# A change to a kernel

A Trainium2 kernel in Tile. Each change is traced through the code before it is run; then its result is given, and at the end why.

## The inputs

From the reference program:

~~~python
D_MODEL = 1024
BATCH = 1
SEQ = 1024
DEPTH = 1
CHUNK = 64
Q_BLOCK = 128
PLE_DIM = 256
GDN_HEADS = 4
GDN_DK = 128
GDN_DV = 128
GDN_CONV = 4
MLA_HEADS = 4
MLA_NOPE = 128
MLA_ROPE = 64
MLA_V = 128
MLA_Q_LORA = 384
MLA_KV_LORA = 256
ROPE_THETA = 10000.0
D_FF = 2816
FFN_CONV = 3
ALPHA = (2.0 * DEPTH) ** 0.25
BETA = (8.0 * DEPTH) ** -0.25
NORM_EPS = 1e-6
GDN_QK = GDN_HEADS * GDN_DK
GDN_VW = GDN_HEADS * GDN_DV
D_IN = 2 * GDN_QK + 2 * GDN_VW + 2 * GDN_HEADS + MLA_Q_LORA + MLA_KV_LORA + MLA_ROPE
D_MIX = GDN_VW + MLA_HEADS * MLA_V
kernel_name = "hybrid_gdn_mla_convffn_deepnorm"
_drawn_inputs = setup_inputs
def setup_inputs(seed: int = 0) -> dict:
    key = jax.random.key(seed)
    ks = jax.random.split(key, 24)
    f32 = jnp.float32
    L = DEPTH
    def nrm(k, shape, scale):
        return jax.random.normal(k, shape, f32) * scale
    dt = jnp.exp(jax.random.uniform(ks[5], (L, GDN_HEADS), f32, math.log(1e-3), math.log(1e-1)))
    return {
        "x": nrm(ks[0], (BATCH, SEQ, D_MODEL), 1.0),
        "p": nrm(ks[1], (L, BATCH, SEQ, PLE_DIM), 1.0),
        "w_in": nrm(ks[2], (L, D_MODEL, D_IN), D_MODEL ** -0.5),
        "gdn_conv_w": nrm(ks[3], (L, GDN_CONV, 2 * GDN_QK + GDN_VW), GDN_CONV ** -0.5),
        "gdn_a_log": jnp.log(jax.random.uniform(ks[4], (L, GDN_HEADS), f32, 1.0, 16.0)),
        "gdn_dt_bias": dt + jnp.log(-jnp.expm1(-dt)),
        "gdn_norm_g": 1.0 + nrm(ks[6], (L, GDN_DV), 0.02),
        "mla_q_norm_g": 1.0 + nrm(ks[7], (L, MLA_Q_LORA), 0.02),
        "mla_w_q_up": nrm(ks[8], (L, MLA_Q_LORA, MLA_HEADS * (MLA_NOPE + MLA_ROPE)), MLA_Q_LORA ** -0.5),
        "mla_kv_norm_g": 1.0 + nrm(ks[9], (L, MLA_KV_LORA), 0.02),
        "mla_w_kv_up": nrm(ks[10], (L, MLA_KV_LORA, MLA_HEADS * (MLA_NOPE + MLA_V)), MLA_KV_LORA ** -0.5),
        "w_out": nrm(ks[11], (L, D_MIX, D_MODEL), BETA * D_MIX ** -0.5),
        "ln1_g": 1.0 + nrm(ks[12], (L, D_MODEL), 0.02),
        "ln1_b": nrm(ks[13], (L, D_MODEL), 0.02),
        "ffn_w_up": nrm(ks[14], (L, D_MODEL, 2 * D_FF), D_MODEL ** -0.5),
        "ffn_conv_w": nrm(ks[15], (L, FFN_CONV, 2 * D_FF), FFN_CONV ** -0.5),
        "ffn_conv_b": nrm(ks[16], (L, 2 * D_FF), 0.01),
        "ffn_w_down": nrm(ks[17], (L, D_FF, D_MODEL), BETA * D_FF ** -0.5),
        "ple_w_gate": nrm(ks[18], (L, D_MODEL, D_MODEL), D_MODEL ** -0.5),
        "ple_b_gate": nrm(ks[19], (L, D_MODEL), 0.01),
        "ple_w_proj": nrm(ks[20], (L, PLE_DIM, D_MODEL), BETA * PLE_DIM ** -0.5),
        "ln2_g": 1.0 + nrm(ks[21], (L, D_MODEL), 0.02),
        "ln2_b": nrm(ks[22], (L, D_MODEL), 0.02),
    }
def setup_inputs(seed=0):
    import zlib
    import numpy as np
    out = dict(_drawn_inputs(seed))
    spreads = {}
    factors = {'gdn_a_log': 2.87,
     'gdn_norm_g': 39.16,
     'mla_q_norm_g': 8.0,
     'mla_kv_norm_g': 8.0,
     'ln1_g': 2.844,
     'ln1_b': 2.722,
     'ffn_conv_b': 8.0,
     'ple_b_gate': 200.0,
     'ln2_g': 20.707,
     'ln2_b': 21.331}
    for name, (base, spread) in spreads.items():
        noise = np.random.default_rng([zlib.crc32(name.encode()), seed]).standard_normal(out[name].shape)
        drawn = base * np.exp(spread * noise) if base else spread * noise
        out[name] = __import__('jax').numpy.asarray(drawn.astype(out[name].dtype))
    for name, factor in factors.items():
        out[name] = (out[name] * factor).astype(out[name].dtype)
    return out
~~~

## The kernel

This version passes the check below.

~~~python
from contextlib import ExitStack
import numpy as np
import concourse.bass as bass
import concourse.tile as tile
from concourse import mybir
from concourse._compat import with_exitstack
F32 = mybir.dt.float32
F32R = mybir.dt.float32r
I32 = mybir.dt.int32
AF = mybir.ActivationFunctionType
ALU = mybir.AluOpType
AX = mybir.AxisListType
P = 128
SEQ = 1024
D = 1024
NH = 4
NTB = SEQ // P
NKT = D // P
D_FF = 2816
NFT = D_FF // P
O_Z = 1536
O_A = 2048
O_CQ = 2056
O_CKV = 2440
O_KR = 2696
ALPHA = 2.0 ** 0.25
EPS = 1e-6
BIG = 2.0 ** 100
SCALE = 192.0 ** -0.5
GROUP = 2
LAST = 4
def _constants():
    i = np.arange(P)
    ident = np.eye(P, dtype=np.float32)
    utri = (i[:, None] <= i[None, :]).astype(np.float32)
    trist = (i[:, None] > i[None, :]).astype(np.float32)
    mask = np.where(i[None, :] <= i[:, None], 0.0, -BIG).astype(np.float32)
    ones = np.ones((P, P), np.float32)
    mats = np.concatenate([ident, utri, trist, ones, mask], axis=1)
    inv = (10000.0 ** (-np.arange(0, 64, 2, dtype=np.float64) / 64.0)).astype(np.float32)
    ang = np.arange(SEQ, dtype=np.float32)[None, :] * inv[:, None]
    cos = np.cos(ang.astype(np.float64)).astype(np.float32)
    sin = np.sin(ang.astype(np.float64)).astype(np.float32)
    rope = np.stack([np.tile(cos, (4, 1)), np.tile(sin, (4, 1))])
    return np.ascontiguousarray(mats), np.ascontiguousarray(rope)
@with_exitstack
def hybrid_block_kernel(
    ctx: ExitStack,
    tc: tile.TileContext,
    x, p, w_in, gdn_conv_w, gdn_a_log, gdn_dt_bias, gdn_norm_g, mla_q_norm_g, mla_w_q_up,
    mla_kv_norm_g, mla_w_kv_up, w_out, ln1_g, ln1_b, ffn_w_up, ffn_conv_w, ffn_conv_b,
    ffn_w_down, ple_w_gate, ple_b_gate, ple_w_proj, ln2_g, ln2_b, c_mats, c_rope, out,
):
    nc = tc.nc
    xf, pf, of = x[0], p[0, 0], out[0]
    cpool = ctx.enter_context(tc.tile_pool(name="cpool", bufs=1))
    sb = ctx.enter_context(tc.tile_pool(name="sb", bufs=1))
    tiny = ctx.enter_context(tc.tile_pool(name="tiny", bufs=2))
    psum = ctx.enter_context(tc.tile_pool(name="psum", bufs=2, space=bass.MemoryType.PSUM))
    BUFS = {"s": 45, "gt": 16, "gp": 10, "raw": 3, "whi": 3, "wlo": 3}
    def sbuf(tag, shape, name, dt=F32):
        return sb.tile(shape, dt, tag=tag, bufs=BUFS[tag], name=name)
    def S(name, shape=None, dt=F32):
        return sbuf("s", shape or [P, 512], name, dt)
    def SR(name, shape=None):
        return S(name, shape, F32R)
    def H(name, shape=None, dt=F32):
        return sbuf("gt", shape or [P, 512], name, dt)
    def HR(name, shape=None):
        return H(name, shape, F32R)
    def A(name):
        return psum.tile([P, 1024], F32, tag="A", name=name)
    def B(name, shape=None):
        return psum.tile(shape or [P, 512], F32, tag="B", name=name)
    def G(name, shape=None):
        return psum.tile(shape or [P, 512], F32, tag="G", name=name)
    def T(name, n, dt=F32):
        return tiny.tile([P, n], dt, tag=name, name=name, bufs=1 if n >= 32 else 2)
    def f32(ap):
        return ap.bitcast(F32)
    def split_w(src, shape, name, sub=None):
        raw = sbuf("raw", shape, f"{name}_raw")
        if not isinstance(src, (list, tuple)):
            src = [(raw, src)]
        else:
            src = [(f(raw), s) for f, s in src]
        for d, s in src:
            nc.sync.dma_start(out=d, in_=s)
        hi = sbuf("whi", shape, f"{name}_hi", F32R)
        lo = sbuf("wlo", shape, f"{name}_lo", F32R)
        split(hi, lo, raw, sub)
        return hi, lo
    def split(hi, lo, src, sub=None):
        nc.scalar.copy(hi, src)
        (sub or nc.vector).tensor_tensor(lo, src, f32(hi), op=ALU.subtract)
    side, since = [], [0]
    def advance():
        since[0] = 0
        while side:
            since[0] = next(side[0], 0)
            if since[0]:
                break
            side.pop(0)
    def finish():
        while side:
            advance()
    def mm3(outs, nk, w_hi, w_lo, r_hi, r_lo):
        for i, o in enumerate(outs):
            for w, r, n in ((w_hi, r_hi, 0), (w_lo, r_hi, 1), (w_hi, r_lo, 2)):
                for k in range(nk):
                    nc.tensor.matmul(o, w(k), r(k, i), start=n == 0 and k == 0, stop=n == 2 and k == nk - 1)
                    since[0] -= 1
                    if side and since[0] <= 0:
                        advance()
    def rsqrt(y, v, n):
        t = T(f"rs_t{n}", n, I32)
        a = T(f"rs_a{n}", n)
        nc.vector.tensor_single_scalar(t, v.bitcast(I32), 1, op=ALU.logical_shift_right)
        nc.vector.tensor_scalar(y.bitcast(I32), t, -1.0, float(0x5F3759DF), op0=ALU.mult, op1=ALU.add)
        for _ in range(3):
            nc.vector.tensor_mul(a, v, y)
            nc.vector.scalar_tensor_tensor(a, a, -0.5, y, op0=ALU.mult, op1=ALU.mult)
            nc.vector.scalar_tensor_tensor(y, a, 1.5, y, op0=ALU.add, op1=ALU.mult)
    mats = cpool.tile([P, 5, P], F32, name="mats")
    nc.sync.dma_start(out=mats, in_=c_mats.rearrange("p (m c) -> p m c", c=P))
    ident, utri, trist, ones = (mats[:, i] for i in range(4))
    matr = cpool.tile([P, 3, P], F32R, name="matr")
    nc.vector.tensor_copy(matr[:, 0], ident)
    nc.vector.tensor_copy(matr[:, 1], utri)
    nc.vector.tensor_copy(matr[:, 2], mats[:, 4])
    identr, utrir, maskr = (matr[:, i] for i in range(3))
    gab = cpool.tile([P, 8], F32, name="gab")
    nc.gpsimd.dma_start(out=gab[:, 0:4], in_=gdn_dt_bias.partition_broadcast(P).rearrange("p o h -> p (o h)"))
    nc.gpsimd.dma_start(out=gab[:, 4:8], in_=gdn_a_log.partition_broadcast(P).rearrange("p o h -> p (o h)"))
    junk = cpool.tile([P, P], F32, name="junk")
    xh = [[None, None] for _ in range(NKT)]
    xl = [[None, None] for _ in range(NKT)]
    xr = []
    for t in range(NTB):
        y = sbuf("gp", [P, 1024], f"xr{t}")
        nc.sync.dma_start(out=y, in_=xf[t * P:(t + 1) * P])
        xr.append(y)
    for hf in range(2):
        for k in range(NKT):
            ps = (B, G)[k % 2](f"xT{hf}{k}")
            for t in range(4):
                nc.tensor.transpose(ps[:, t * P:(t + 1) * P], xr[hf * 4 + t][:, k * P:(k + 1) * P], ident)
            xh[k][hf], xl[k][hf] = SR(f"xh{k}{hf}"), SR(f"xl{k}{hf}")
            split(xh[k][hf], xl[k][hf], ps)
    w_in_v = w_in[0].rearrange("(k p) f -> p k f", p=P)
    def project(name, cols, m=P):
        src = []
        at = 0
        for c0, n in cols:
            src.append((lambda raw, at=at, n=n: raw[:, :, at:at + n], w_in_v[:, :, c0:c0 + n]))
            at += n
        hi, lo = split_w(src, [P, NKT, m], name)
        ps = A(name)
        mm3([ps[0:m, 0:512], ps[0:m, 512:1024]], NKT, lambda k: hi[:, k], lambda k: lo[:, k],
            lambda k, i: xh[k][i], lambda k, i: xl[k][i])
        return ps
    def conv_taps(dst, ps, taps, width):
        for i in range(1, width):
            for hf in range(2):
                lo_t = i if hf == 0 else 0
                d = dst[hf][:, lo_t:512]
                s = ps[:, hf * 512 + lo_t - i:hf * 512 + 512 - i]
                nc.vector.scalar_tensor_tensor(d, s, taps[i], d, op0=ALU.mult, op1=ALU.add)
    rows1 = S("rows1", [54, P])
    nc.sync.dma_start(out=rows1[0:48], in_=gdn_conv_w[0].rearrange("t (f p) -> (t f) p", p=P))
    nc.sync.dma_start(out=rows1[48:49], in_=gdn_norm_g)
    nc.sync.dma_start(out=rows1[49:52], in_=mla_q_norm_g[0].rearrange("(f p) -> f p", p=P))
    nc.sync.dma_start(out=rows1[52:54], in_=mla_kv_norm_g[0].rearrange("(f p) -> f p", p=P))
    pv = B("pv1", [P, 54])
    nc.tensor.transpose(pv, rows1, ident[0:54, 0:54])
    vec1 = cpool.tile([P, 54], F32, name="vec1")
    nc.vector.tensor_copy(vec1, pv)
    ps = project("w_rab", [(O_KR, 64), (O_A, 8)], 72)
    krr = [S("krr0", [64, 512]), S("krr1", [64, 512])]
    abT = [S("abT0", [8, 512]), S("abT1", [8, 512])]
    for hf in range(2):
        c = slice(hf * 512, hf * 512 + 512)
        nc.scalar.copy(abT[hf], ps[64:72, c])
        nc.scalar.copy(krr[hf], ps[0:64, c])
    abp = B("abp", [P, NTB, 8])
    for t in range(NTB):
        nc.tensor.transpose(abp[:, t], abT[t // 4][:, (t % 4) * P:(t % 4 + 1) * P], ident[0:8, 0:8])
    gs = cpool.tile([P, 11, NTB, NH], F32, name="gs")
    beta, nbe, egc, erev, etot, rq, g_t, tmp32, kss, br, bk = (gs[:, i] for i in range(11))
    xa = T("xa", NTB * NH).rearrange("p (t h) -> p t h", h=NH)
    ua = T("ua", NTB * NH).rearrange("p (t h) -> p t h", h=NH)
    za = T("za", NTB * NH).rearrange("p (t h) -> p t h", h=NH)
    z2 = T("z2", NTB * NH).rearrange("p (t h) -> p t h", h=NH)
    bexp = T("bexp", NTB * NH).rearrange("p (t h) -> p t h", h=NH)
    nc.scalar.activation(bexp, abp[:, :, 4:8], AF.Exp, scale=-1.0)
    nc.vector.tensor_scalar_add(bexp, bexp, 1.0)
    nc.vector.reciprocal(beta, bexp)
    nc.vector.tensor_tensor(xa, abp[:, :, 0:4], gab[:, None, 0:4].broadcast_to([P, NTB, NH]), op=ALU.add)
    nc.vector.scalar_tensor_tensor(ua, xa, -1.0, xa, op0=ALU.mult, op1=ALU.min)
    nc.scalar.activation(ua, ua, AF.Exp)
    nc.vector.tensor_scalar_add(za, ua, 2.0)
    nc.vector.reciprocal(za, za)
    nc.vector.tensor_mul(za, za, ua)
    nc.vector.tensor_mul(z2, za, za)
    nc.vector.tensor_scalar(tmp32, z2, 2.0 / 15.0, 2.0 / 13.0, op0=ALU.mult, op1=ALU.add)
    for c in (11.0, 9.0, 7.0, 5.0, 3.0, 1.0):
        nc.vector.tensor_mul(tmp32, tmp32, z2)
        nc.vector.tensor_scalar_add(tmp32, tmp32, 2.0 / c)
    nc.vector.tensor_mul(tmp32, tmp32, za)
    nc.vector.scalar_tensor_tensor(tmp32, xa, 0.0, tmp32, op0=ALU.max, op1=ALU.add)
    ea = T("ea", NH)
    nc.scalar.activation(ea, gab[:, 4:8], AF.Exp)
    nc.vector.scalar_tensor_tensor(g_t, tmp32, -1.0, ea[:, None, :].broadcast_to([P, NTB, NH]), op0=ALU.mult, op1=ALU.mult)
    g_hi = cpool.tile([P, NTB, NH], F32R, name="g_hi")
    g_lo = cpool.tile([P, NTB, NH], F32R, name="g_lo")
    nc.vector.tensor_copy(g_hi, g_t)
    nc.vector.tensor_sub(g_lo, g_t, f32(g_hi))
    cum = B("cum", [P, 3, NTB * NH])
    g_flat = g_t.rearrange("p t h -> p (t h)")
    nc.tensor.matmul(cum[:, 0], utri, g_flat, start=True, stop=True)
    nc.tensor.matmul(cum[:, 1], trist, g_flat, start=True, stop=True)
    nc.tensor.matmul(cum[:, 2], ones, g_flat, start=True, stop=True)
    nc.scalar.activation(gs[:, 2:5].rearrange("p a t h -> p a (t h)"), cum, AF.Exp)
    nc.vector.scalar_tensor_tensor(nbe, beta, -1.0, egc, op0=ALU.mult, op1=ALU.mult)
    kd_d = tc.dram_tile([NTB, P, 512], F32, name="kd_d")
    qv_d = tc.dram_tile([3, NH, P, SEQ], F32, name="qv_d")
    l_d = tc.dram_tile([NTB, NH, P * P], F32, name="l_d")
    tb_d = tc.dram_tile([P, 1024], F32, name="tb_d")
    ub_d = tc.dram_tile([P, 1024], F32, name="ub_d")
    def qkv_tile(f, name, y=None):
        ps = project(name, [(f * P, P)])
        y = y or [S(f"{name}_0"), S(f"{name}_1")]
        taps = [vec1[:, (3 - i) * 12 + f:(3 - i) * 12 + f + 1] for i in range(4)]
        for hf in range(2):
            nc.scalar.activation(y[hf], ps[:, hf * 512:hf * 512 + 512], AF.Identity, scale=taps[0])
        conv_taps(y, ps, taps, 4)
        for hf in range(2):
            nc.scalar.activation(y[hf], y[hf], AF.Silu)
        return y
    def heads(ap):
        return ap.rearrange("p (h c) -> p h c", c=P)
    def bc(col):
        return col.unsqueeze(2).broadcast_to([P, NH, P])
    def sumsq(dst, ps):
        for h in range(NH):
            nc.scalar.activation(junk, ps[:, h * P:(h + 1) * P], AF.Square, accum_out=dst[:, h:h + 1])
    hs = [slice(h * P, (h + 1) * P) for h in range(NH)]
    blk = [(t // 4, slice((t % 4) * P, (t % 4 + 1) * P)) for t in range(NTB)]
    et_d = tc.dram_tile([NTB, P, 512], F32, name="et_d")
    kt = []
    for h in range(NH):
        pair = sbuf("gp", [P, 2, 512], f"kt{h}")
        kt.append(qkv_tile(4 + h, f"k{h}", [pair[:, 0], pair[:, 1]]))
        kq = B(f"k_ss{h}", [P, NTB])
        for hf in range(2):
            y = S(f"kq{h}{hf}")
            nc.scalar.activation(y, kt[h][hf], AF.Square)
            for t in range(4):
                nc.tensor.matmul(kq[:, 4 * hf + t:4 * hf + t + 1], y[:, t * P:(t + 1) * P], ones[:, 0:1], start=True, stop=True)
        nc.vector.tensor_scalar_add(kss[:, :, h], kq, EPS)
    flat = lambda v: v.rearrange("p t h -> p (t h)")
    rsqrt(flat(br), flat(kss), NTB * NH)
    nc.vector.tensor_mul(bk, br, br)
    nc.vector.tensor_mul(br, br, beta)
    nc.vector.tensor_mul(nbe, nbe, bk)
    nc.vector.tensor_mul(bk, bk, beta)
    l_pairs = [sbuf("gp", [P, 2, 512], f"l{j}") for j in range(NTB // 2)]
    lms = [l_pairs[t // 2][:, t % 2] for t in range(NTB)]
    def decay(t):
        tp = B(f"tp{t}")
        nc.tensor.matmul(tp, identr, maskr.unsqueeze(1).broadcast_to([P, NH, P]), start=True, stop=False)
        for i, g_ in enumerate((g_hi, g_lo)):
            gg = HR(f"gg{t}{i}")
            nc.gpsimd.tensor_tensor(heads(gg), trist.unsqueeze(1).broadcast_to([P, NH, P]), bc(f32(g_[:, t])), op=ALU.mult)
            nc.tensor.matmul(tp, utrir, gg, start=False, stop=i == 1)
        ee = H(f"ee{t}")
        nc.scalar.activation(ee, tp, AF.Exp)
        return ee
    def key_products(t, ee):
        hf, c = blk[t]
        kkp = B(f"kk_ps{t}")
        for h in range(NH):
            nc.tensor.matmul(kkp[:, hs[h]], kt[h][hf][:, c], kt[h][hf][:, c], start=True, stop=True)
        lm = lms[t]
        for h in range(NH):
            nc.vector.scalar_tensor_tensor(lm[:, hs[h]], kkp[:, hs[h]], bk[:, t, h:h + 1], ee[:, hs[h]], op0=ALU.mult, op1=ALU.mult)
        nc.sync.dma_start(out=l_d[t].rearrange("h (p c) -> p h c", c=P), in_=heads(lm))
        ps = G(f"kt_ps{t}")
        for h in range(NH):
            nc.tensor.transpose(ps[:, hs[h]], kt[h][hf][:, c], ident)
        kd = H(f"kd{t}")
        for h in range(NH):
            nc.scalar.mul(kd[:, hs[h]], ps[:, hs[h]], erev[:, t, h:h + 1])
        nc.sync.dma_start(out=kd_d[t], in_=kd)
    def decay_out(t, ee):
        ep = G(f"etp{t}")
        for h in range(NH):
            nc.tensor.transpose(ep[:, hs[h]], ee[:, hs[h]], ident)
        et = H(f"et{t}")
        nc.scalar.copy(et, ep)
        nc.sync.dma_start(out=et_d[t], in_=et)
    def key_side():
        ees = {}
        for j in range(NTB + 2):
            if j < NTB:
                ees[j] = decay(j)
            yield 8
            if 1 <= j <= NTB:
                key_products(j - 1, ees[j - 1])
            if j >= 2:
                decay_out(j - 2, ees.pop(j - 2))
            yield 8
    whole = {}
    def solve():
        lb = sbuf("gp", [P, 32, 32], "lb")
        lv = l_d.rearrange("t h (i r c) -> i (t h) r c", i=4, c=P)
        for i in range(4):
            nc.sync.dma_start(out=lb[32 * i:32 * i + 32], in_=lv[i, :, :, 32 * i:32 * i + 32])
        tb_ = sbuf("gp", [P, 32, 32], "tb_")
        nc.gpsimd.memset(tb_, 0.0)
        nc.gpsimd.memset(tb_.rearrange("p r s -> p (r s)")[:, 0:1024:33], 1.0)
        for j in range(31):
            n, m = 31 - j, j + 1
            tv = H(f"sv_tmp{j}")[:, 0:n * m].rearrange("p (a b) -> p a b", b=m)
            nc.vector.tensor_tensor(tv, lb[:, m:, j:j + 1].broadcast_to([P, n, m]),
                                    tb_[:, j:j + 1, 0:m].broadcast_to([P, n, m]), op=ALU.mult)
            nc.vector.tensor_sub(tb_[:, m:, 0:m], tb_[:, m:, 0:m], tv)
        nc.sync.dma_start(out=tb_d.rearrange("(b i) f -> i b f", i=4), in_=tb_.rearrange("p r s -> p (r s)"))
        nc.vector.tensor_copy(lb, tb_.rearrange("p r s -> p s r"))
        nc.sync.dma_start(out=ub_d.rearrange("(b i) f -> i b f", i=4), in_=lb.rearrange("p r s -> p (r s)"))
        for name, d in (("tw", tb_d), ("uw", ub_d)):
            v = d.rearrange("(b i) (r s) -> (i r) b s", i=4, s=32)
            whole[name] = []
            for hf in range(2):
                y = S(f"{name}{hf}", [P, 16, 32])
                nc.sync.dma_start(out=y, in_=v[:, 16 * hf:16 * hf + 16])
                whole[name].append(y.rearrange("p (t h) s -> p t h s", h=NH))
        yield 216
    def inverse(j):
        u = l_pairs[j].rearrange("p t (h c) -> p t h c", c=P)
        tw, uw = (whole[n][j // 2][:, 2 * (j % 2):2 * (j % 2) + 2] for n in ("tw", "uw"))
        th = [(t, h) for t in range(2) for h in range(NH)]
        ti = H(f"ti{j}", [64, 2, NH, 64])
        nc.gpsimd.memset(ti[0:32, :, :, 32:64], 0.0)
        nc.gpsimd.tensor_copy(ti[0:32, :, :, 0:32], tw[0:32])
        nc.gpsimd.tensor_copy(ti[32:64, :, :, 32:64], tw[32:64])
        for i in range(2, 4):
            nc.gpsimd.tensor_copy(u[32 * i:32 * i + 32, :, :, 32 * i:32 * i + 32], uw[32 * i:32 * i + 32])
        pw = B(f"inv_w{j}", [96, 2, NH, 32])
        for t, h in th:
            nc.tensor.matmul(pw[0:32, t, h], u[32:64, t, h, 0:32], uw[32:64, t, h], start=True, stop=True)
            nc.tensor.matmul(pw[64:96, t, h], u[96:128, t, h, 64:96], uw[96:128, t, h], start=True, stop=True)
        nw = H(f"nw{j}", [96, 2, NH, 32])
        for i in (0, 64):
            nc.scalar.mul(nw[i:i + 32], pw[i:i + 32], -1.0)
        yield
        pu = G(f"inv_u{j}", [P, 2, NH, 64])
        for t, h in th:
            nc.tensor.matmul(pu[0:32, t, h, 0:32], tw[0:32, t, h], nw[0:32, t, h], start=True, stop=True)
            nc.tensor.matmul(pu[32:64, t, h, 32:64], nw[0:32, t, h], tw[0:32, t, h], start=True, stop=True)
            nc.tensor.matmul(pu[64:96, t, h, 0:32], tw[64:96, t, h], nw[64:96, t, h], start=True, stop=True)
        nc.vector.tensor_copy(u[64:96, :, :, 96:128], pu[64:96, :, :, 0:32])
        nc.vector.tensor_copy(ti[32:64, :, :, 0:32], pu[32:64, :, :, 32:64])
        nc.vector.tensor_copy(u[0:32, :, :, 32:64], pu[0:32, :, :, 0:32])
        nc.gpsimd.memset(u[96:128, :, :, 64:96], 0.0)
        yield
        pw2 = B(f"inv_w2{j}", [64, 2, NH, 64])
        for t, h in th:
            nc.tensor.matmul(pw2[:, t, h], u[64:128, t, h, 0:64], u[64:128, t, h, 64:128], start=True, stop=True)
        nw2 = H(f"nw2{j}", [64, 2, NH, 64])
        nc.scalar.mul(nw2, pw2, -1.0)
        nc.gpsimd.tensor_copy(u[0:32, :, :, 0:32], uw[0:32])
        nc.gpsimd.tensor_copy(u[32:64, :, :, 32:64], uw[32:64])
        nc.gpsimd.memset(u[32:64, :, :, 0:32], 0.0)
        nc.gpsimd.memset(u[64:128, :, :, 0:64], 0.0)
        yield
        pu2 = G(f"inv_u2{j}", [64, 2, NH, 64])
        for t, h in th:
            nc.tensor.matmul(pu2[:, t, h], ti[:, t, h], nw2[:, t, h], start=True, stop=True)
        nc.vector.tensor_copy(u[0:64, :, :, 64:128], pu2)
        yield
    def inverses():
        going = []
        for j in range(NTB // 2 + 3):
            if j < NTB // 2:
                going.append(inverse(j))
            for g in list(going):
                if next(g, "end") == "end":
                    going.remove(g)
            yield 16
    qv_v = qv_d.rearrange("a h p t -> a p h t")
    mix_d = tc.dram_tile([4, P, 4, 512], F32, name="mix_d")
    def load_chunk(name, a, t):
        y = H(f"{name}{t}")
        nc.sync.dma_start(out=heads(y), in_=qv_v[a, :, :, t * P:(t + 1) * P])
        return y
    loaded, ready, outs, stepped = {}, {}, {}, {}
    states = [None]
    def load(t):
        et, kd = H(f"etc{t}"), H(f"kdc{t}")
        nc.sync.dma_start(out=et, in_=et_d[t])
        nc.sync.dma_start(out=kd, in_=kd_d[t])
        loaded[t] = load_chunk("qc", 1, t), load_chunk("vc", 0, t), et, kd
    def before_q(t):
        hf, c = blk[t]
        qc, vc, et, kd = loaded[t]
        qk = B(f"qk_ps{t}")
        for h in range(NH):
            nc.tensor.matmul(qk[:, hs[h]], kt[h][hf][:, c], qc[:, hs[h]], start=True, stop=True)
        nc.vector.tensor_mul(et, qk, et)
        qp = B(f"qt_ps{t}")
        for h in range(NH):
            nc.tensor.transpose(qp[:, hs[h]], qc[:, hs[h]], ident)
        ss = T("q_ss", NH)
        sumsq(ss, qp)
        nc.vector.tensor_scalar(rq[:, t], ss, EPS, P * EPS, op0=ALU.add, op1=ALU.mult)
    def before_v(t):
        qc, vc, et, kd = loaded.pop(t)
        vp = B(f"v_ps{t}")
        for h in range(NH):
            nc.tensor.transpose(vp[:, hs[h]], vc[:, hs[h]], ident)
        r = H(f"r{t}")
        nc.vector.tensor_tensor(heads(r), heads(vp), bc(br[:, t]), op=ALU.mult)
        ready[t] = qc, et, r, kd
    def old_state(t):
        (hf, c), state, r = blk[t], states[t], ready[t][2]
        if state is None:
            return
        ks = G(f"ks_ps{t}")
        for h in range(NH):
            nc.tensor.matmul(ks[:, hs[h]], kt[h][hf][:, c], state[:, hs[h]], start=True, stop=True)
        for h in range(NH):
            nc.vector.scalar_tensor_tensor(r[:, hs[h]], ks[:, hs[h]], nbe[:, t, h:h + 1], r[:, hs[h]], op0=ALU.mult, op1=ALU.add)
    def new_values(t):
        qc, et, r, kd = ready.pop(t)
        vnp = G(f"vn_ps{t}")
        for h in range(NH):
            nc.tensor.matmul(vnp[:, hs[h]], lms[t][:, hs[h]], r[:, hs[h]], start=True, stop=True)
        vn = H(f"vn{t}")
        nc.scalar.copy(vn, vnp)
        stepped[t] = qc, et, kd, vn
    def new_state(t):
        qc, et, kd, vn = stepped[t]
        if t == NTB - 1:
            return
        sps = G(f"s_ps{t}")
        for h in range(NH):
            nc.tensor.matmul(sps[:, hs[h]], kd[:, hs[h]], vn[:, hs[h]], start=True, stop=True)
        new, state = H(f"state{t}"), states[t]
        if state is None:
            nc.vector.tensor_copy(new, sps)
        else:
            for h in range(NH):
                nc.vector.scalar_tensor_tensor(new[:, hs[h]], state[:, hs[h]], etot[:, t, h:h + 1], sps[:, hs[h]], op0=ALU.mult, op1=ALU.add)
        states.append(new)
    def chunk_out(t):
        qc, et, kd, vn = stepped.pop(t)
        state = states[t]
        o = H(f"o{t}")
        if state is not None:
            o1 = G(f"o1_ps{t}")
            for h in range(NH):
                nc.tensor.matmul(o1[:, hs[h]], qc[:, hs[h]], state[:, hs[h]], start=True, stop=True)
            for h in range(NH):
                nc.scalar.mul(o[:, hs[h]], o1[:, hs[h]], egc[:, t, h:h + 1])
        o2 = G(f"o2_ps{t}")
        for h in range(NH):
            nc.tensor.matmul(o2[:, hs[h]], et[:, hs[h]], vn[:, hs[h]], start=True, stop=True)
        if state is not None:
            nc.vector.tensor_add(o, o2, o)
        else:
            nc.vector.tensor_copy(o, o2)
        ms, f1, f2 = T("o_ms", NH), T("o_f1", NH), T("o_f2", NH)
        sumsq(ms, o)
        nc.vector.scalar_tensor_tensor(f1, ms, 1.0 / P, rq[:, t], op0=ALU.mult, op1=ALU.add)
        rsqrt(f2, f1, NH)
        nc.gpsimd.tensor_tensor(heads(o), heads(o), bc(f2), op=ALU.mult)
        outs[t] = o
    def mix_out(t):
        o = outs.pop(t)
        op = B(f"oT_ps{t}")
        for h in range(NH):
            nc.tensor.transpose(op[:, hs[h]], o[:, hs[h]], ident)
        zc = load_chunk("zc", 2, t)
        nc.vector.scalar_tensor_tensor(zc, op, vec1[:, 48:49], zc, op0=ALU.mult, op1=ALU.mult)
        nc.sync.dma_start(out=mix_d[t // 4, :, :, (t % 4) * P:(t % 4 + 1) * P], in_=heads(zc))
    def scan():
        def each(*steps):
            for f, t in steps:
                if 0 <= t < NTB:
                    f(t)
        each((load, 0), (load, 1))
        yield 12
        each((before_q, 0), (before_v, 0))
        yield 8
        for t in range(NTB + 2):
            each((old_state, t), (before_q, t + 1), (load, t + 2))
            yield 12
            each((new_values, t), (before_v, t + 1), (mix_out, t - 2))
            yield 10
            each((new_state, t), (chunk_out, t - 1))
            yield 10
    side += [key_side(), solve(), inverses(), scan()]
    for a, f0 in ((0, 8), (1, 0)):
        for h in range(NH):
            y = qkv_tile(f0 + h, f"vq{a}{h}")
            for hf in range(2):
                nc.sync.dma_start(out=qv_d[a, h, :, hf * 512:hf * 512 + 512], in_=y[hf])
    for h in range(NH):
        ps = project(f"z{h}", [(O_Z + h * P, P)])
        for hf in range(2):
            y = S(f"z{h}_{hf}")
            nc.scalar.activation(y, ps[:, hf * 512:hf * 512 + 512], AF.Silu)
            nc.sync.dma_start(out=qv_d[2, h, :, hf * 512:hf * 512 + 512], in_=y)
    def compress(name, col, n):
        raws, tot = [], None
        for f in range(n):
            ps = project(f"{name}{f}", [(col + f * P, P)])
            if f < 2:
                whole = sbuf("gp", [P, 2, 512], f"{name}{f}")
                raw = [whole[:, 0], whole[:, 1]]
            else:
                raw = [S(f"{name}{f}_0"), S(f"{name}{f}_1")]
            sq = [S(f"{name}q{f}_0"), S(f"{name}q{f}_1")]
            for hf in range(2):
                c = slice(hf * 512, hf * 512 + 512)
                nc.scalar.copy(raw[hf], ps[:, c])
                nc.scalar.activation(sq[hf], ps[:, c], AF.Square)
                if tot is not None:
                    nc.gpsimd.tensor_tensor(tot[hf], tot[hf], sq[hf], op=ALU.add)
            raws.append(raw)
            tot = tot or sq
            yield raws, tot
    def compress_norm(name, n, gcol, raws, tot):
        hi, lo = [[None, None] for _ in range(n)], [[None, None] for _ in range(n)]
        ss = A(f"{name}_ss")[:, 0:NTB]
        for t in range(NTB):
            nc.tensor.matmul(ss[:, t:t + 1], tot[t // 4][:, (t % 4) * P:(t % 4 + 1) * P], ones[:, 0:1], start=True, stop=True)
        v, rs = T("c_v", NTB), T("c_rs", NTB)
        nc.vector.tensor_scalar(v, ss, 1.0 / (n * P), EPS, op0=ALU.mult, op1=ALU.add)
        rsqrt(rs, v, NTB)
        rows = A(f"{name}_rs")
        for hf in range(2):
            c = slice(hf * 512, hf * 512 + 512)
            dg = tot[hf].rearrange("p (t c) -> p t c", c=P)
            nc.gpsimd.tensor_tensor(dg, ident.unsqueeze(1).broadcast_to([P, 4, P]),
                                    rs[:, hf * 4:hf * 4 + 4].unsqueeze(2).broadcast_to([P, 4, P]), op=ALU.mult)
            nc.tensor.matmul(rows[:, c], ones, tot[hf], start=True, stop=True)
            for f in range(n):
                y = raws[f][hf]
                nc.vector.scalar_tensor_tensor(y, y, vec1[:, gcol + f:gcol + f + 1], rows[:, c], op0=ALU.mult, op1=ALU.mult)
                hi[f][hf], lo[f][hf] = SR(f"{name}h{f}_{hf}"), SR(f"{name}l{f}_{hf}")
                split(hi[f][hf], lo[f][hf], y, nc.gpsimd)
        return hi, lo
    for got in compress("ckv", O_CKV, 2):
        pass
    ckh, ckl = compress_norm("ckv", 2, 52, *got)
    for got in compress("cq", O_CQ, 3):
        pass
    cqh, cql = compress_norm("cq", 3, 49, *got)
    cos, sin = [], []
    for hf in range(2):
        for lst, i in ((cos, 0), (sin, 1)):
            y = S(f"rope{i}{hf}")
            nc.sync.dma_start(out=y, in_=c_rope[i, :, hf * 512:hf * 512 + 512])
            lst.append(y)
    k_hh, k_ll = [], []
    for hf in range(2):
        c1, c2 = S(f"kc{hf}", [64, 512]), S(f"ks{hf}", [64, 512])
        y = krr[hf]
        nc.vector.tensor_mul(c1, y, cos[hf][0:64])
        nc.vector.tensor_mul(c2[0:32], y[32:64], sin[hf][32:64])
        nc.vector.tensor_mul(c2[32:64], y[0:32], sin[hf][0:32])
        nc.vector.tensor_sub(c1[0:32], c1[0:32], c2[0:32])
        nc.vector.tensor_add(c1[32:64], c1[32:64], c2[32:64])
        hh, ll = SR(f"k_hh{hf}"), SR(f"k_ll{hf}", [64, 512])
        split(hh[0:64], ll, c1)
        nc.sync.dma_start(out=f32(hh[64:128]), in_=f32(hh[0:64]))
        k_hh.append(hh)
        k_ll.append(ll)
    wq_v = mla_w_q_up[0].rearrange("(k p) (h c) -> p k h c", p=P, c=192)
    rps = []
    for i in range(2):
        hi, lo = split_w([(lambda raw, k=k: raw[:, k].rearrange("p (h c) -> p h c", c=32), wq_v[:, k, :, 128 + 32 * i:160 + 32 * i]) for k in range(3)],
                         [P, 3, P], f"wqr{i}", nc.gpsimd)
        ps = A(f"qr{i}")
        mm3([ps[:, 0:512], ps[:, 512:1024]], 3, lambda k: hi[:, k], lambda k: lo[:, k],
            lambda k, i_: cqh[k][i_], lambda k, i_: cql[k][i_])
        rps.append(ps)
    q_rot = [[None, None] for _ in range(NH)]
    for hf in range(2):
        c = slice(hf * 512, hf * 512 + 512)
        m = [S(f"qm{i}{hf}") for i in range(4)]
        nc.vector.tensor_mul(m[0], rps[0][:, c], cos[hf])
        nc.vector.tensor_mul(m[1], rps[1][:, c], sin[hf])
        nc.vector.tensor_mul(m[2], rps[0][:, c], sin[hf])
        nc.vector.tensor_mul(m[3], rps[1][:, c], cos[hf])
        nc.vector.tensor_sub(m[0], m[0], m[1])
        nc.vector.tensor_add(m[2], m[2], m[3])
        for h in range(NH):
            q_rot[h][hf] = SR(f"q_rot{h}_{hf}")
        for i in range(2):
            hi, lo = SR(f"qrh{i}{hf}"), SR(f"qrl{i}{hf}")
            split(hi, lo, m[2 * i], nc.gpsimd)
            for h in range(NH):
                nc.sync.dma_start(out=f32(q_rot[h][hf][32 * i:32 * i + 32]), in_=f32(hi[32 * h:32 * h + 32]))
                nc.sync.dma_start(out=f32(q_rot[h][hf][64 + 32 * i:96 + 32 * i]), in_=f32(lo[32 * h:32 * h + 32]))
    wkv_v = mla_w_kv_up[0].rearrange("(k p) (h c) -> p k h c", p=P, c=256)
    mm_d = tc.dram_tile([NH, P, 2, 512], F32, name="mm_d")
    values, keys, queries = {}, {}, {}
    def value_pair(h):
        wh, wl = split_w([(lambda raw, k=k: raw[:, k].rearrange("p (h c) -> p h c", c=P), wkv_v[:, k, h:h + 2, 128:256]) for k in range(2)],
                         [P, 2, 256], f"wv{h}", nc.gpsimd)
        values[h // 2] = []
        for t2 in range(NTB // 2):
            if t2 % 2 == 0:
                pa = A(f"v_{h}_{t2}").rearrange("p (a b c) -> p a b c", b=2, c=256)
            ps = pa[:, t2 % 2]
            for tt in range(2):
                t = 2 * t2 + tt
                c = slice((t % 4) * P, (t % 4 + 1) * P)
                mm3([ps[:, tt]], 2, lambda k: ckh[k][t // 4][:, c], lambda k: ckl[k][t // 4][:, c],
                    lambda k, i: wh[:, k], lambda k, i: wl[:, k])
            v = sbuf("gp", [P, 2, 2, 256], f"v{h}_{t2}", F32R)
            split(v[:, 0], v[:, 1], ps)
            values[h // 2].append(v)
    def up(name, src, nk, chi, clo):
        hi, lo = split_w(src, [P, nk, P], f"w{name}", nc.gpsimd)
        ps = A(name)
        mm3([ps[:, 0:512], ps[:, 512:1024]], nk, lambda k: hi[:, k], lambda k: lo[:, k],
            lambda k, i: chi[k][i], lambda k, i: clo[k][i])
        oh, ol = [], []
        for hf in range(2):
            a, b = SR(f"{name}h{hf}"), SR(f"{name}l{hf}")
            split(a, b, ps[:, hf * 512:hf * 512 + 512])
            oh.append(a)
            ol.append(b)
        return oh, ol
    def head_in(h):
        keys[h] = up(f"kn{h}", wkv_v[:, :, h, 0:128], 2, ckh, ckl)
        queries[h] = up(f"qn{h}", wq_v[:, :, h, 0:128], 3, cqh, cql)
    def scores(h, qq):
        (knh, knl), (qnh, qnl) = keys[h], queries[h]
        prob = []
        for qb in (2 * qq, 2 * qq + 1):
            nk = (qb + 1) * P
            qs = slice((qb % 4) * P, (qb % 4 + 1) * P)
            hf = qb // 4
            ps = A(f"s{h}_{qb}")
            for b in range((nk + 511) // 512):
                n = max(256, min(512, nk - 512 * b))
                o_ = ps[:, b * 512:b * 512 + n]
                nc.tensor.matmul(o_, qnh[hf][:, qs], knh[b][:, 0:n], start=True, stop=False)
                nc.tensor.matmul(o_, qnh[hf][:, qs], knl[b][:, 0:n], start=False, stop=False)
                nc.tensor.matmul(o_, qnl[hf][:, qs], knh[b][:, 0:n], start=False, stop=False)
                nc.tensor.matmul(o_, q_rot[h][hf][:, qs], k_hh[b][:, 0:n], start=False, stop=False)
                nc.tensor.matmul(o_, q_rot[h][hf][0:64, qs], k_ll[b][:, 0:n], start=False, stop=True)
            nc.vector.memset(ps[0:64, nk - 64:nk], -3.0e38)
            mx = T("mx", 1)
            nc.vector.tensor_reduce(mx, ps[:, 0:nk], axis=AX.X, op=ALU.max)
            nc.vector.tensor_scalar_mul(mx, mx, -SCALE)
            sm, rinv = T("sm", 1), T("rinv", 1)
            y = sbuf("gp", [P, 1024], f"p{h}_{qb}")
            nc.scalar.activation(y[:, 0:nk], ps[:, 0:nk], AF.Exp, bias=mx, scale=SCALE, accum_out=sm)
            nc.vector.reciprocal(rinv, sm)
            nc.vector.tensor_scalar_mul(y[:, 0:nk], y[:, 0:nk], rinv)
            prob.append(y)
        return prob
    def attend(h, qq, prob):
        pts = []
        for j2 in range(qq + 1):
            pt = G(f"pt{h}_{qq}_{j2}", [P, 2, 256])
            for jj in range(2):
                j = 2 * j2 + jj
                for qi in range(2):
                    d = pt[:, jj, qi * P:(qi + 1) * P]
                    if j > 2 * qq + qi:
                        nc.vector.memset(d, 0.0)
                    else:
                        nc.tensor.transpose(d, prob[qi][:, j * P:(j + 1) * P], ident)
            a, b = HR(f"pth{h}_{qq}_{j2}", [P, 2, 256]), HR(f"ptl{h}_{qq}_{j2}", [P, 2, 256])
            split(a, b, pt)
            pts.append((a, b))
        v = values[h // 2]
        vs = slice((h % 2) * P, (h % 2 + 1) * P)
        ov = B(f"ov{h}_{qq}", [P, 256])
        mm3([ov], 2 * qq + 2, lambda j: v[j // 2][:, 0, j % 2, vs], lambda j: v[j // 2][:, 1, j % 2, vs],
            lambda j, i: pts[j // 2][0][:, j % 2], lambda j, i: pts[j // 2][1][:, j % 2])
        y = H(f"ovs{h}_{qq}", [P, 256])
        nc.scalar.copy(y, ov)
        nc.sync.dma_start(out=mm_d[h, :, qq // 2, (qq % 2) * 256:(qq % 2) * 256 + 256], in_=y)
    value_pair(0)
    head_in(0)
    todo = None
    for h in range(NH):
        for qq in range(NTB // 2):
            prob = scores(h, qq)
            if side:
                advance()
            if todo is not None:
                attend(*todo)
            todo = (h, qq, prob)
            if qq == 1 and h < NH - 1:
                if h % 2 == 1:
                    value_pair(h + 1)
                head_in(h + 1)
    attend(*todo)
    def broadcast_row(name, src, tag):
        y = sbuf(tag, [P, 2, 512], name)
        nc.sync.dma_start(out=y, in_=src.rearrange("o (h c) -> o h c", c=512).partition_broadcast(P).rearrange("p o h c -> p (o h) c"))
        return y
    def split_wide(name, src, tag):
        raw = sbuf("raw", [P, 2, 512], f"{name}_raw")
        nc.sync.dma_start(out=raw, in_=src)
        if tag == "s":
            parts = [(SR(f"{name}h{i}"), SR(f"{name}l{i}")) for i in range(2)]
        else:
            hi, lo = sbuf(tag, [P, 2, 512], f"{name}h", F32R), sbuf(tag, [P, 2, 512], f"{name}l", F32R)
            parts = [(hi[:, i], lo[:, i]) for i in range(2)]
        for i in range(2):
            split(*parts[i], raw[:, i])
        return parts
    def layer_norm(r, g, b, final=False):
        st, mv, v, rs, nm = T("ln_st", 12), T("ln_mv", 2), T("ln_v", 1), T("ln_rs", 1), T("ln_nm", 1)
        for i in range(2):
            nc.vector.bn_stats(st[:, 6 * i:6 * i + 6], r[:, i])
        nc.vector.bn_aggr(mv, st)
        nc.vector.tensor_scalar_add(v, mv[:, 1:2], EPS)
        rsqrt(rs, v, 1)
        nc.vector.scalar_tensor_tensor(nm, mv[:, 0:1], -1.0, rs, op0=ALU.mult, op1=ALU.mult)
        if not final:
            nc.scalar.activation(r, r, AF.Identity, scale=rs, bias=nm)
            nc.vector.tensor_mul(r, r, g)
            nc.gpsimd.tensor_tensor(r, r, b, op=ALU.add)
            return
        nc.vector.tensor_scalar(r[:, 0], r[:, 0], mv[:, 0:1], rs, op0=ALU.subtract, op1=ALU.mult)
        nc.scalar.activation(r[:, 1], r[:, 1], AF.Identity, scale=rs, bias=nm)
        for i, e in enumerate((nc.vector, nc.gpsimd)):
            e.tensor_tensor(r[:, i], r[:, i], g[:, i], op=ALU.mult)
            e.tensor_tensor(r[:, i], r[:, i], b[:, i], op=ALU.add)
    w_out_v = w_out[0].rearrange("(k p) c -> p k c", p=P)
    wo = [[None, None] for _ in range(NKT)]
    for dh in range(2):
        for k2 in range(NKT // 2):
            res = split_wide(f"wo{dh}{k2}", w_out_v[:, 2 * k2:2 * k2 + 2, dh * 512:dh * 512 + 512], "s")
            for i in range(2):
                wo[2 * k2 + i][dh] = res[i]
    g1, b1 = broadcast_row("g1", ln1_g, "gp"), broadcast_row("b1", ln1_b, "gp")
    hT_h = [[None, None] for _ in range(NKT)]
    hT_l = [[None, None] for _ in range(NKT)]
    acc = []
    for t in range(NTB):
        hf, c = t // 4, slice((t % 4) * P, (t % 4 + 1) * P)
        mh, ml = split_w([(lambda raw: raw[:, 0:NH], mix_d[hf, :, :, c]),
                          (lambda raw: raw[:, NH:], mm_d[:, :, hf, c].rearrange("h p c -> p h c"))],
                         [P, NKT, P], f"mix{t}")
        xr = sbuf("raw", [P, 1024], f"xres{t}")
        nc.sync.dma_start(out=xr, in_=xf[t * P:(t + 1) * P])
        rt = sbuf("gp", [P, 2, 512], f"h{t}")
        r = [rt[:, 0], rt[:, 1]]
        for dh in range(2):
            ps = B(f"mixp{t}{dh}")
            mm3([ps], NKT, lambda k: mh[:, k], lambda k: ml[:, k],
                lambda k, i: wo[k][dh][0], lambda k, i: wo[k][dh][1])
            nc.vector.scalar_tensor_tensor(r[dh], xr[:, dh * 512:dh * 512 + 512], ALPHA, ps, op0=ALU.mult, op1=ALU.add)
        layer_norm(rt, g1, b1)
        acc.append(rt)
    for hf in range(2):
        for k in range(NKT):
            ps = G(f"hT{hf}{k}")
            for t in range(4):
                nc.tensor.transpose(ps[:, t * P:(t + 1) * P], acc[hf * 4 + t][:, k // 4, (k % 4) * P:(k % 4 + 1) * P], ident)
            hT_h[k][hf], hT_l[k][hf] = SR(f"hTh{k}{hf}"), SR(f"hTl{k}{hf}")
            split(hT_h[k][hf], hT_l[k][hf], ps)
    pT = [[None, None] for _ in range(2)]
    for hf in range(2):
        pr = sbuf("raw", [P, 4, 256], f"pr{hf}")
        nc.sync.dma_start(out=pr, in_=pf[hf * 512:hf * 512 + 512].rearrange("(t p) c -> p t c", p=P))
        for k in range(2):
            ps = B(f"pT{hf}{k}")
            for t in range(4):
                nc.tensor.transpose(ps[:, t * P:(t + 1) * P], pr[:, t, k * P:(k + 1) * P], ident)
            a, b = HR(f"pTh{hf}{k}"), HR(f"pTl{hf}{k}")
            split(a, b, ps)
            pT[k][hf] = (a, b)
    w_gate_v = ple_w_gate[0].rearrange("(k p) c -> p k c", p=P)
    w_proj_v = ple_w_proj[0].rearrange("(k p) c -> p k c", p=P)
    bg = broadcast_row("bg", ple_b_gate, "gp")
    for cq4 in range(4):
        c0 = cq4 * 256
        dh, cs = c0 // 512, slice(c0 % 512, c0 % 512 + 256)
        wpr, wph, wpl = S(f"wpr{cq4}", [P, 2, 256]), SR(f"wph{cq4}", [P, 2, 256]), SR(f"wpl{cq4}", [P, 2, 256])
        nc.sync.dma_start(out=wpr, in_=w_proj_v[:, :, c0:c0 + 256])
        split(wph, wpl, wpr)
        wg = [split_w(w_gate_v[:, 4 * i:4 * i + 4, c0:c0 + 256], [P, 4, 256], f"wg{cq4}{i}") for i in range(2)]
        for t in range(NTB):
            c, hf = slice((t % 4) * P, (t % 4 + 1) * P), t // 4
            gp = B(f"gp{cq4}{t}", [P, 256])
            mm3([gp], NKT, lambda k: hT_h[k][hf][:, c], lambda k: hT_l[k][hf][:, c],
                lambda k, i: wg[k // 4][0][:, k % 4], lambda k, i: wg[k // 4][1][:, k % 4])
            pp = G(f"pp{cq4}{t}", [P, 256])
            mm3([pp], 2, lambda k: pT[k][hf][0][:, c], lambda k: pT[k][hf][1][:, c],
                lambda k, i: wph[:, k], lambda k, i: wpl[:, k])
            y = S(f"gt{cq4}{t}", [P, 256])
            nc.vector.tensor_add(y, gp, bg[:, dh, cs])
            nc.scalar.activation(y, y, AF.Sigmoid)
            nc.vector.tensor_mul(y, pp, y)
            nc.vector.scalar_tensor_tensor(acc[t][:, dh, cs], acc[t][:, dh, cs], ALPHA, y, op0=ALU.mult, op1=ALU.add)
    vec2 = cpool.tile([P, 2 * 88], F32, name="vec2")
    cw_v = ffn_conv_w[0].rearrange("t (f p) -> t f p", p=P)
    cb_v = ffn_conv_b[0].rearrange("(f p) -> f p", p=P)
    for i, srcs in enumerate(((cw_v[0], cw_v[1]), (cw_v[2], cb_v))):
        rows2 = S(f"rows2{i}", [88, P])
        for j, s in enumerate(srcs):
            nc.sync.dma_start(out=rows2[44 * j:44 * j + 44], in_=s)
        pv = B(f"pv2{i}", [P, 88])
        nc.tensor.transpose(pv, rows2, ident[0:88, 0:88])
        nc.vector.tensor_copy(vec2[:, 88 * i:88 * i + 88], pv)
    w_up_v = ffn_w_up[0].rearrange("(k p) f -> p k f", p=P)
    def up_tile(f, name):
        hi, lo = split_w(w_up_v[:, :, f * P:(f + 1) * P], [P, NKT, P], name)
        ps = A(name)
        mm3([ps[:, 0:512], ps[:, 512:1024]], NKT, lambda k: hi[:, k], lambda k: lo[:, k],
            lambda k, i: hT_h[k][i], lambda k, i: hT_l[k][i])
        y = [S(f"{name}_0"), S(f"{name}_1")]
        taps = [vec2[:, (2 - i) * 44 + f:(2 - i) * 44 + f + 1] for i in range(3)]
        for hf in range(2):
            nc.scalar.activation(y[hf], ps[:, hf * 512:hf * 512 + 512], AF.Identity, scale=taps[0], bias=vec2[:, 132 + f:133 + f])
        conv_taps(y, ps, taps, 3)
        return y
    def down(group, gT, wd, last):
        for t in range(NTB):
            c, hf = slice((t % 4) * P, (t % 4 + 1) * P), t // 4
            for dh in range(2):
                ps = (B, G)[dh](f"dn{group}_{t}{dh}")
                mm3([ps], len(gT), lambda k: gT[k][hf][0][:, c], lambda k: gT[k][hf][1][:, c],
                    lambda k, i: wd[k][dh][0], lambda k, i: wd[k][dh][1])
                nc.vector.tensor_add(acc[t][:, dh], ps, acc[t][:, dh])
            if last:
                layer_norm(acc[t], g2, b2, t == NTB - 1)
                nc.sync.dma_start(out=of[t * P:(t + 1) * P], in_=acc[t].rearrange("p h c -> p (h c)"))
    g2 = b2 = None
    gT, wd = [], []
    for f in range(NFT):
        gate = up_tile(f, f"fg{f}")
        up_ = up_tile(NFT + f, f"fu{f}")
        parts = []
        for hf in range(2):
            nc.scalar.activation(gate[hf], gate[hf], AF.Silu)
            nc.vector.tensor_mul(up_[hf], up_[hf], gate[hf])
            a, b = HR(f"gTh{f}_{hf}"), HR(f"gTl{f}_{hf}")
            split(a, b, up_[hf])
            parts.append((a, b))
        gT.append(parts)
        src = ffn_w_down[0][f * P:(f + 1) * P, :].rearrange("p (h c) -> p h c", c=512)
        wd.append(split_wide(f"wd{f}", src, "gp" if f == NFT - LAST else "s"))
        last = f == NFT - 1
        if last:
            g2, b2 = broadcast_row("g2", ln2_g, "raw"), broadcast_row("b2", ln2_b, "raw")
        if last or f < NFT - LAST and len(gT) == GROUP:
            down(f, gT, wd, last)
            gT, wd = [], []
_INS = ["x", "p", "w_in", "gdn_conv_w", "gdn_a_log", "gdn_dt_bias", "gdn_norm_g", "mla_q_norm_g", "mla_w_q_up",
        "mla_kv_norm_g", "mla_w_kv_up", "w_out", "ln1_g", "ln1_b", "ffn_w_up", "ffn_conv_w", "ffn_conv_b",
        "ffn_w_down", "ple_w_gate", "ple_b_gate", "ple_w_proj", "ln2_g", "ln2_b"]
_OUTS = [((1, 1024, 1024), "float32")]
def kernel(**inputs):
    import concourse.bacc as _bacc
    from concourse.bass_utils import run_bass_kernel_spmd as _run
    nc = _bacc.Bacc("TRN2", target_bir_lowering=False, num_devices=1)
    arrays, args = {}, []
    mats, rope = _constants()
    given = [(name, np.ascontiguousarray(inputs[name])) for name in _INS]
    for name, a in given + [("c_mats", mats), ("c_rope", rope)]:
        arrays[f"in_{name}_dram"] = a
        args.append(nc.dram_tensor(f"in_{name}_dram", a.shape, mybir.dt.from_np(a.dtype), kind="ExternalInput").ap())
    for i, (shape, dtype) in enumerate(_OUTS):
        dt = mybir.dt.from_np(np.dtype(dtype))
        args.append(nc.dram_tensor(f"out_{i}_dram", shape, dt, kind="ExternalOutput").ap())
    with tile.TileContext(nc) as tc:
        hybrid_block_kernel(tc, *args)
    r = _run(nc, [arrays], core_ids=[0])
    got = tuple(r.results[0][f"out_{i}_dram"] for i in range(len(_OUTS)))
    return got[0]
~~~

## The check

Each version is built for the chip and then run in the instruction-level simulator with its race detector on. The run must end, and the outputs must be finite and agree with the reference within bounds. A version can fail by a data race, a semaphore race, a deadlock, NaN or inf, wrong values, a read of memory that it has not written, or a refusal by the build. The simulator fills memory that was never written with NaN and refuses most reads of bytes that still belong to an earlier tile. Tile gives a tile its slot at its first write; tiles of one tag take their slots in the order in which the code first writes them, while other ready work may be reordered; a deadlock over slots is found when the kernel is built.

## Change 1, to the kernel above

~~~diff
--- before.py
+++ after.py
@@ -319,7 +319,10 @@
         tb_ = sbuf("gp", [P, 32, 32], "tb_")
         nc.gpsimd.memset(tb_, 0.0)
         nc.gpsimd.memset(tb_.rearrange("p r s -> p (r s)")[:, 0:1024:33], 1.0)
+        yield 24
         for j in range(31):
+            if j % 3 == 2:
+                yield 10
             n, m = 31 - j, j + 1
             tv = H(f"sv_tmp{j}")[:, 0:n * m].rearrange("p (a b) -> p a b", b=m)
             nc.vector.tensor_tensor(tv, lb[:, m:, j:j + 1].broadcast_to([P, n, m]),
@@ -335,7 +338,7 @@
                 y = S(f"{name}{hf}", [P, 16, 32])
                 nc.sync.dma_start(out=y, in_=v[:, 16 * hf:16 * hf + 16])
                 whole[name].append(y.rearrange("p (t h) s -> p t h s", h=NH))
-        yield 216
+        yield 36
     def inverse(j):
         u = l_pairs[j].rearrange("p t (h c) -> p t h c", c=P)
         tw, uw = (whole[n][j // 2][:, 2 * (j % 2):2 * (j % 2) + 2] for n in ("tw", "uw"))
@@ -394,7 +397,7 @@
         y = H(f"{name}{t}")
         nc.sync.dma_start(out=heads(y), in_=qv_v[a, :, :, t * P:(t + 1) * P])
         return y
-    loaded, ready, outs, stepped = {}, {}, {}, {}
+    loaded, ready, outs, stepped, gated = {}, {}, {}, {}, []
     states = [None]
     def load(t):
         et, kd = H(f"etc{t}"), H(f"kdc{t}")
@@ -493,12 +496,17 @@
         yield 12
         each((before_q, 0), (before_v, 0))
         yield 8
-        for t in range(NTB + 2):
+        for t in range(NTB + 1):
             each((old_state, t), (before_q, t + 1), (load, t + 2))
             yield 12
-            each((new_values, t), (before_v, t + 1), (mix_out, t - 2))
+            each((new_values, t), (before_v, t + 1))
+            if gated and outs:
+                mix_out(min(outs))
             yield 10
             each((new_state, t), (chunk_out, t - 1))
+            yield 10
+        while outs:
+            mix_out(min(outs))
             yield 10
     side += [key_side(), solve(), inverses(), scan()]
     for a, f0 in ((0, 8), (1, 0)):
@@ -512,6 +520,7 @@
             y = S(f"z{h}_{hf}")
             nc.scalar.activation(y, ps[:, hf * 512:hf * 512 + 512], AF.Silu)
             nc.sync.dma_start(out=qv_d[2, h, :, hf * 512:hf * 512 + 512], in_=y)
+    gated.append(True)
     def compress(name, col, n):
         raws, tot = [], None
         for f in range(n):
~~~

### Trace

**Step 1. Hunks.**
- `solve`: `yield 24` before the loop, `yield 10` at each `j % 3 == 2`, and a last yield of 36 instead of 216. It touches tags "gp" (`lb`, `tb_`), "gt" (`sv_tmp`) and "s" (`tw`, `uw`).
- `gated`: a new list.
- `scan`: nine trips instead of ten. `mix_out` runs only `if gated and outs`, on `min(outs)`, and a tail drains `outs`. It touches "gt" tiles `o`, `zc`, PSUM tag B, and DRAM `qv_d[2]`, `mix_d`.
- `gated.append(True)` after the z loop.

**Step 2. Clock of the side work.** `mm3` counts matmuls; one `project` is 2·3·8 = 48. After `side +=`, the v and q projects take matmuls 1 to 384 and the z projects 385 to 576. `since[0]` is negative at first, so `key_side` begins at matmul 1. It has 20 yields of 8 and ends at 161. `solve` starts there: 24 leads to 185, and j = 2, 5, …, 29 give ten yields of 10, leading to 285. The last 36 leads to 321. `inverses` makes 7 yields of 16 and ends at 433, where `scan` starts. In the old version `scan` started at 161 + 216 + 112 = 489.

**Step 3. Do `lb` and `tb_` now collide in "gp"?** Live in that tag are four `kt`, four `l` pairs, `lb` and `tb_`, which is 10 of 10. The next first write is `ckv0`, after matmul 576. The solve is traced out at 285, so nothing new falls in between. `whole` gets its four "s" tiles at 285, and they are last read before 433. Closed by those counts.

**Step 4. Are q and v written before the loads?** `load(0)` is traced at 433. The last `qv_d[1]` DMA is traced after matmul 384, so it comes earlier in code and the dependency is tracked. For z, the last DMA into `qv_d[2]` comes after 576, and `gated.append(True)` follows it. Every `mix_out` in the trips therefore reads z already written, and the tail, which has no test, begins at 453 + 32·9 = 741, after 576. Closed by the `gated` test and the clock.

**Step 5. When does `mix_out` run?** From 433: 12, then 8, so trip t begins at 453 + 32t. The middle is at 465 + 32t and the end part at 475 + 32t. The middles of t = 2, 3, 4 are at 529, 561 and 593, and `gated` is set after 576. The first `mix_out` is thus at t = 4. `chunk_out(0)`, `(1)` and `(2)` run at the ends of t = 1, 2 and 3, so `o0` and `o1` are live at the start of trip 3. In the old order `mix_out(0)` came at t = 2 (489 + 20 + 64 + 12 = 585) and `mix_out(1)` at t = 3. Trips 4 to 8 and the tail cover all eight blocks: 0 to 4 in trips 4 to 8, and 5, 6, 7 in the tail. Nothing is lost there.

**Step 6. Does "gt" with 16 slots carry the extra `o` tiles?** Main code writes no "gt" tile at this stage. Live at the start of trip t = 3, each with a use still to come:
- `etc2`, `etc3`, `etc4`: 3 (`chunk_out(2)` is at the end of trip 3)
- `qc2`, `qc3`, `qc4`: 3
- `kdc3`, `kdc4`: 2
- `vc4`: 1, `r3`: 1, `vn2`: 1
- `state1` (`states[2]`, for `chunk_out(2)`) and `state2`: 2
- `o0`, `o1`: 2

The sum is 15. `load(5)` then first-writes `etc5`, `kdc5`, `qc5` and `vc5`, making 19.

**Step 7. What can be released before `vc5` gets its slot?** First writes of one tag keep code order, so `vn3`, `r4`, `state3` and `o2` all stand behind `vc5`.
- `r3`: the matmul into `vn_ps3` reads it last and needs no "gt" slot. It can go.
- `vc4`: the transposes into `v_ps4` read it last. It can go.
- `kdc3`: `new_state(3)` needs `vn3`. It is blocked.
- `etc2`, `qc2`, `vn2`, `state1`: their last readers write `o1_ps2` and `o2_ps2` in tag G, after `s_ps3` in that tag's order. `s_ps3` needs `vn3`, so these are blocked.
- `o0`, `o1`: their readers write `oT_ps0` and `oT_ps1` in tag B, after `qk_ps5`, `qt_ps5` and `v_ps5`. `v_ps5` reads `vc5`, so these are blocked.

19 − 2 = 17, and the tag has 16. `vc5` never gets a slot.

**Step 8. Does the same count wrongly condemn the old order?** There trip 3 starts with only `o1`, so the sum is 14 and with loads 18. `r3`, `vc4` and also `o1` can go, since `mix_out(1)` stands in the middle of that trip and its transposes need only a B slot beside `v_ps4`. That leaves 15. `vn3` makes 16, and `s_ps3` then releases `kdc3`. `o1_ps2` next releases `qc2` and `state1`, so `r4`, `zc` and the rest follow. The old order fits with little to spare, which agrees with its passing.

**Step 9. Could lookahead rescue trip 3 of the new order?** In trip 2 it can. After `load(4)` there are 18 − 2 = 16 live, and `vn2` needs one more. `before_q(4)` and `v_ps4` may be pulled forward, which releases `vc4`. In trip 3 `vc4` is already in the count of Step 7. The next lookahead is `qk_ps5` and `qt_ps5`. These work in place on `etc5` and keep `qc5`, so they free nothing, and `v_ps5` needs the blocked `vc5`. The question ends as a cycle: `vc5` waits for a slot, every slot's release waits for `vn3`, `r4` or `vc5`, and those stand at or behind `vc5` in the tag.

**Step 10. Remaining places.** `gated` is a list made before `scan` is called, and `outs` inside `scan` is the dict, since `mm3`'s parameter is local to it. `mix_d` would be fully written by about matmul 771, before the output projection. No new operand form appears.

**Step 11. Weighing.** The DRAM order closes through `gated` and the clock, and "gp" and "s" close by the counts. The held `o0` and `o1` put "gt" one slot over in trip 3 on every order that keeps the first writes of a tag. The forecast is a slot deadlock, found at build.

Verdict before the run: it deadlocks (chance of passing: 8 in 100).

### Result

The version deadlocked.

~~~text
DeadlockException: Deadlock detected!
Tile vn2_2412 (needed by I-2413, InstTensorCopy from kernel.py::443) is waiting for a slot of tag 'gt' of pool 'sb' (bufs=16); all of that tag's slots are held by etc1_2086, etc2_2155, etc3_2255, etc4_2374, kdc2_2156, kdc3_2256, kdc4_2375, o0_2309, qc1_2090, qc2_2159, qc3_2259, qc4_2378, state0_2204, state1_2304, vc4_2380, vn1_2280.
Tile v_ps4_2542 (needed by I-2543, InstMatmult from kernel.py::424) is waiting for a slot of tag 'B' of pool 'psum' (bufs=2); all of that tag's slots are held by qt_ps4_2504, v_ps3_2414.
Tile v0_3_3718 (needed by I-3719, InstTensorCopy from kernel.py::94) is waiting for a slot of tag 'gp' of pool 'sb' (bufs=10); all of that tag's slots are held by kt0_371, kt1_451, kt2_531, kt3_611, l1_709, l2_710, l3_711, v0_0_3672, v0_1_3687, v0_2_3703.
Tile wkn2_hi_4309 (needed by I-4311, InstTensorCopy from kernel.py::94) is waiting for a slot of tag 'whi' of pool 'sb' (bufs=3); all of that tag's slots are held by wkn1_hi_3866, wqn1_hi_3893, wv2_hi_4241.
Tile wqn3_raw_4708 (needed by I-4709, InstDMACopy from kernel.py::88) is waiting for a slot of tag 'raw' of pool 'sb' (bufs=3); all of that tag's slots are held by wkn2_raw_4307, wkn3_raw_4681, wqn2_raw_4334.
Tile s0_1_3797 (needed by I-3798, InstMatmult from kernel.py::662) is waiting for a slot of tag 'A' of pool 'psum' (bufs=2); all of that tag's slots are held by s0_0_3781, v_0_2_3690.
If the tiles on a line above must be live at the same time, raise bufs= for their tag or give some of them another tag.
  line 889, in kernel: with tile.TileContext(nc) as tc:
~~~

## Trying a fix

Step 9 lets trip 2 escape, but the first line shows vn2 already without a slot. The 16 holders are etc1 to etc4, qc1 to qc4, kdc2 to kdc4, vc4, vn1, state0, state1 and o0. Freeing vc4 needs v_ps4, which waits in tag B behind qt_ps4 and v_ps3. v_ps3 waits for r3, behind vn2; qt_ps4 waits for sumsq, whose write to junk follows that of o1, also behind vn2. The gate on mix_out set this off: mix_out(0) would have freed o0 in trip 2. The gate must hold o tiles until z is written, so the four tiles of load(t + 2) must come later. Placed before new_state, load(5) would leave state3 without a slot in trip 3, so it belongs after chunk_out.

~~~diff
--- before.py
+++ after.py
@@ -498,5 +498,5 @@
         yield 8
         for t in range(NTB + 1):
-            each((old_state, t), (before_q, t + 1), (load, t + 2))
+            each((old_state, t), (before_q, t + 1))
             yield 12
             each((new_values, t), (before_v, t + 1))
@@ -504,5 +504,5 @@
                 mix_out(min(outs))
             yield 10
-            each((new_state, t), (chunk_out, t - 1))
+            each((new_state, t), (chunk_out, t - 1), (load, t + 2))
             yield 10
         while outs:
~~~

Trip 2 starts with 14 live "gt" tiles, trip 3 with 15, and trips 4 and 5 with 16 including three o tiles. The matmul into vn_ps frees r before vn needs a slot; v_ps then frees vc, and new_state frees kdc. Each load still precedes its before_q by code order. Trips 4 and 5 leave no spare slot at their start, so a missed hold could deadlock again, but the recount closes. Chance of passing: 88 in 100.

The patched version passed the check.

The run confirms that moving `load` closes the deadlock without a second fault; the patched version was not run on a chip. The patch cures the fault and keeps the gate and the earlier scan. It gives up tracing `(load, t + 2)` before `new_values`, so those loads get their slots later. By count, `load` could also stand between `new_state` and `chunk_out`, since `o2_ps2` can then free `etc2` and `vn2`. The claim above that a place before `new_state` leaves `state3` without a slot does not hold by count for a place directly before it: `r4` has then released `v_ps4`, so the transposes into `v_ps5` can run ahead and free `vc5` for `state3`. No run tested the place directly before `new_state`.

## Why change 1 failed

The deciding rule, given with the check, is that tiles of one tag are first written in code order, so a load traced early holds its slots against every later first write. What protected these lines before the change was `(mix_out, t - 2)`: in trip 2 its transposes stood directly behind `v_ps3` in tag B and needed only a B slot, so the old `o` tile was released without waiting for `r3`.

On a chip. The build stops while the instructions are being ordered, so no program exists and nothing reaches a chip.

The trace in hindsight. Step 5 decided the case by finding that `mix_out(0)` slips to trip 4 while `o` tiles stay live. The forecast of a slot deadlock held, but its trip and tile were wrong.

Step 9 is false in "In trip 2 it can". Its own sum of 18 − 2 = 16, with `vn2` one more, is exactly the message's list, but it credits `v_ps4` without counting the B slots that this needs.

Step 11 is false in "one slot over in trip 3": the overflow is in trip 2, at `vn2`, not at `vc5`. Steps 6 and 7 count a trip that the failing version did not reach.

The clock of Step 2 recounts correctly. The patched version keeps that clock and passes with only the place of `load` changed.

To carry over. When a change postpones the last reader of a tile in a shared tag, count the tag's live slots at every first write from the first trip affected. Credit a lookahead release only after checking that the reader's own PSUM tag can advance without the blocked write.
